# A change to a kernel

A Trainium2 kernel in Tile. Each change is traced through the code before it is run; then its result is given, and at the end why.

## The inputs

From the reference program:

~~~python
D_MODEL = 1024
BATCH = 1
SEQ = 1024
DEPTH = 2
N_Q_A = 8
N_KV_A = 2
HEAD_DIM_A = 64
W_A = N_Q_A * HEAD_DIM_A
W_KV_A = N_KV_A * HEAD_DIM_A
WINDOW = 128
BLOCK = 128
N_HEADS_B = 4
HEAD_DIM_B = 128
W_B = N_HEADS_B * HEAD_DIM_B
N_HEADS_C = 4
DK_C = 128
DV_C = 256
WK_C = N_HEADS_C * DK_C
WV_C = N_HEADS_C * DV_C
GATE_RANK = 16
GATE_TEMP = 16.0
N_MEM = 256
N_HEADS_M = 4
HEAD_DIM_M = 128
W_M = N_HEADS_M * HEAD_DIM_M
CHUNK = 16
EPS = 1e-6
MASK_VALUE = -1e30
MIN_GATE = 1e-30
N_EVEN = (DEPTH + 1) // 2
N_ODD = DEPTH // 2
EVEN_SIZES = (W_A, W_KV_A, W_KV_A, W_A, W_B, W_B, W_B, W_B, W_B, W_M, W_M)
ODD_SIZES = (WK_C, WK_C, WV_C, WV_C, GATE_RANK, GATE_RANK, W_M, W_M)
EVEN_IN = sum(EVEN_SIZES)
ODD_IN = sum(ODD_SIZES)
MIX_EVEN = W_A + W_B + W_M
MIX_ODD = WV_C + W_M
kernel_name = "hybrid_bidir_swa_hgrn2_gla_mem"
_drawn_inputs = setup_inputs
def setup_inputs(seed: int = 0) -> dict:
    key = jax.random.key(seed)
    ks = jax.random.split(key, 18)
    nrm = lambda k, shape, scale: jax.random.normal(k, shape, jnp.float32) * scale
    return {
        "x": nrm(ks[0], (BATCH, SEQ, D_MODEL), 1.0),
        "mem": nrm(ks[1], (BATCH, N_MEM, D_MODEL), 1.0),
        "norm_even": 1.0 + nrm(ks[2], (N_EVEN, D_MODEL), 0.02),
        "w_in_even": nrm(ks[3], (N_EVEN, D_MODEL, EVEN_IN), D_MODEL ** -0.5),
        "sink": nrm(ks[4], (N_EVEN, N_Q_A), 0.5),
        "lb_param": nrm(ks[5], (N_EVEN, 2, W_B), 0.5),
        "hgrn_norm": 1.0 + nrm(ks[6], (N_EVEN, W_B), 0.02),
        "w_out_even": nrm(ks[7], (N_EVEN, MIX_EVEN, D_MODEL), MIX_EVEN ** -0.5),
        "norm_odd": 1.0 + nrm(ks[8], (N_ODD, D_MODEL), 0.02),
        "w_in_odd": nrm(ks[9], (N_ODD, D_MODEL, ODD_IN), D_MODEL ** -0.5),
        "w_gate_up": nrm(ks[10], (N_ODD, 2, GATE_RANK, WK_C), GATE_RANK ** -0.5),
        "b_gate": nrm(ks[11], (N_ODD, 2, WK_C), 0.1),
        "gla_norm": 1.0 + nrm(ks[12], (N_ODD, WV_C), 0.02),
        "w_out_odd": nrm(ks[13], (N_ODD, MIX_ODD, D_MODEL), MIX_ODD ** -0.5),
        "mem_norm": 1.0 + nrm(ks[14], (D_MODEL,), 0.02),
        "w_mem_kv": nrm(ks[15], (DEPTH, D_MODEL, 2 * W_M), D_MODEL ** -0.5),
        "final_norm": 1.0 + nrm(ks[16], (D_MODEL,), 0.02),
    }
def setup_inputs(seed=0):
    import zlib
    import numpy as np
    out = dict(_drawn_inputs(seed))
    spreads = {}
    factors = {'norm_even': 4.539,
     'sink': 8.0,
     'hgrn_norm': 6.768,
     'norm_odd': 3.461,
     'b_gate': 3.184,
     'gla_norm': 6.894,
     'mem_norm': 8.0,
     'final_norm': 2.858}
    for name, (base, spread) in spreads.items():
        noise = np.random.default_rng([zlib.crc32(name.encode()), seed]).standard_normal(out[name].shape)
        drawn = base * np.exp(spread * noise) if base else spread * noise
        out[name] = __import__('jax').numpy.asarray(drawn.astype(out[name].dtype))
    for name, factor in factors.items():
        out[name] = (out[name] * factor).astype(out[name].dtype)
    return out
~~~

## The kernel

This version passes the check below.

~~~python
import math
from contextlib import ExitStack
import concourse.bass as bass
import concourse.tile as tile
from concourse import mybir
from concourse.masks import make_identity
from concourse._compat import with_exitstack
F32 = mybir.dt.float32
F32R = mybir.dt.float32r
I32 = mybir.dt.int32
AF = mybir.ActivationFunctionType
ALU = mybir.AluOpType
AX = mybir.AxisListType
PSUM = bass.MemoryType.PSUM
P = 128
D = 1024
SEQ = 1024
NT = SEQ // P
KT = D // P
EPS = 1e-6
NMEM = 256
MASK = -1e30
def sub(a, off, dims):
    return bass.AP(tensor=a.tensor, offset=a.offset + off, ap=[a.ap[0]] + [list(d) for d in dims])
def f32(a):
    return a.bitcast(F32)
@with_exitstack
def tile_kernel(ctx, tc, x, mem, norm_even, w_in_even, sink, lb_param, hgrn_norm, w_out_even,
                norm_odd, w_in_odd, w_gate_up, b_gate, gla_norm, w_out_odd,
                mem_norm, w_mem_kv, final_norm, out):
    nc = tc.nc
    x, mem, out = x[0], mem[0], out[0]
    w_in = [w_in_even[0], w_in_odd[0]]
    w_out = [w_out_even[0], w_out_odd[0]]
    cp = ctx.enter_context(tc.tile_pool(name="cp", bufs=1))
    sb = ctx.enter_context(tc.tile_pool(name="sb", bufs=1))
    pp = ctx.enter_context(tc.tile_pool(name="pp", bufs=1, space=PSUM))
    dp = ctx.enter_context(tc.tile_pool(name="dp", bufs=1, space=bass.MemoryType.DRAM))
    BUFS = dict(hT=4, wr=2, wh=3, wl=3, big=2, t8=3, i4=4, s4=4, ms=3, xi=2, t2=3, sf=4, sm=7, sm5=2, tsm=2)
    PTAG = dict(mm="mm", lv="lv", at="at", so="so", u="lv", kt="at")
    PBUFS = dict(mm=2, lv=2, at=2, so=2)
    n_ = [0]
    def st(shape, tag, dt=F32):
        n_[0] += 1
        return sb.tile(shape, dt, tag=tag, name=f"{tag}_{n_[0]}", bufs=BUFS[tag])
    def pt(tag, shape=(P, 512)):
        n_[0] += 1
        tag = PTAG[tag]
        return pp.tile(list(shape), F32, tag=tag, name=f"p{tag}_{n_[0]}", bufs=PBUFS[tag])
    ident = cp.tile([P, P], F32, name="ident", tag="ident")
    make_identity(nc, ident)
    NV = 52
    vrow = st([NV, P], "t2")
    V_NE, V_NO, V_MN, V_HN, V_GN, V_LB, V_BG = 0, 8, 16, 24, 28, 36, 44
    for off, src, n in ((V_NE, norm_even[0], 8), (V_NO, norm_odd[0], 8), (V_MN, mem_norm, 8),
                        (V_HN, hgrn_norm[0], 4), (V_GN, gla_norm[0], 8)):
        nc.gpsimd.dma_start(vrow[off:off + n, :], src.rearrange("(a p) -> a p", p=P))
    nc.gpsimd.dma_start(vrow[V_LB:V_LB + 8, :], lb_param[0].rearrange("d (a p) -> (d a) p", p=P))
    nc.gpsimd.dma_start(vrow[V_BG:V_BG + 8, :], b_gate[0].rearrange("d (a p) -> (d a) p", p=P))
    vps = pt("so", (P, NV))
    nc.tensor.transpose(vps, vrow, ident[:NV, :NV])
    vec = cp.tile([P, NV], F32, name="vec", tag="vec")
    nc.vector.tensor_copy(vec, vps)
    lbv = vec[:, V_LB:V_LB + 8]
    lbt = cp.tile([P, 4, 8], F32, name="lbt", tag="lbt")
    lbx, lbe, lblo, lb1 = (lbt[:, i, :] for i in range(4))
    nc.vector.tensor_tensor(lbx, lbv, lbv, ALU.max)
    nc.vector.tensor_tensor(lbx, lbv, lbx, ALU.subtract)
    nc.scalar.activation(lbe, lbx, AF.Exp)
    nc.vector.reciprocal(lbx, lbe)
    nc.vector.tensor_tensor(lbe, lbe, lbx, ALU.mult)
    nc.vector.tensor_tensor(lblo, lbe, lbe, ALU.subtract)
    nc.vector.tensor_scalar(lb1, lblo, -1.0, 1.0, ALU.mult, ALU.add)
    mi = cp.tile([P, 2, 32], I32, name="mi", tag="mi")
    nc.gpsimd.iota(mi[:, 0, :], pattern=[[0, 32]], base=0, channel_multiplier=1)
    nc.gpsimd.iota(mi[:, 1, :], pattern=[[1, 32]], base=0, channel_multiplier=0)
    nc.vector.tensor_tensor(mi[:, 0, :], mi[:, 0, :], mi[:, 1, :], ALU.bitwise_xor)
    nc.vector.tensor_scalar(mi[:, 0, :], mi[:, 0, :], 31, None, ALU.bitwise_and)
    masks = {}
    for w in (16, 8, 4, 2, 1):
        m = cp.tile([P, 32], I32, name=f"mask{w}", tag=f"mask{w}")
        if w < 16:
            nc.vector.tensor_scalar(mi[:, 1, :], mi[:, 0, :], float(w), None, ALU.is_ge)
            nc.vector.tensor_scalar(m, mi[:, 0, :], float(2 * w), None, ALU.is_lt)
            nc.vector.tensor_tensor(m, m, mi[:, 1, :], ALU.mult)
        else:
            nc.vector.tensor_scalar(m, mi[:, 0, :], float(w), None, ALU.is_lt)
        masks[w] = m
    qsc = cp.tile([P, 4], F32, name="qsc", tag="qsc")
    nsl = cp.tile([P, 8], F32, name="nsl", tag="nsl")
    skr = cp.tile([P, 8], F32, name="skr", tag="skr")
    sks = cp.tile([P, 8], F32, name="sks", tag="sks")
    nc.gpsimd.dma_start(skr, sink[0:1, :].to_broadcast([P, 8]) if hasattr(sink, "to_broadcast") else sink[0].partition_broadcast(P))
    for h in range(8):
        g, kv = h % 4, h // 4
        nc.gpsimd.memset(qsc[64 * kv:64 * kv + 64, g:g + 1], 0.125 * 2.0 ** (h + 1))
        nc.gpsimd.memset(nsl[:, h:h + 1], -(2.0 ** -(h + 1)))
        nc.vector.tensor_scalar(sks[:, h:h + 1], skr[:, h:h + 1], 2.0 ** (h + 1), None, ALU.mult)
    def rsqrt(ss, n, scale):
        w = st([P, 3, 8], "sm")
        a, y, t = (w[:, i, :n] for i in range(3))
        nc.vector.tensor_scalar(a, ss, scale, EPS, ALU.mult, ALU.add)
        ti = t.bitcast(I32)
        nc.vector.tensor_scalar(ti, a.bitcast(I32), 1, None, ALU.logical_shift_right)
        nc.vector.tensor_scalar(y.bitcast(I32), ti, -1, 0x5F3759DF, ALU.mult, ALU.add)
        for _ in range(3):
            nc.vector.tensor_tensor(t, y, y, ALU.mult)
            nc.vector.scalar_tensor_tensor(t, t, -0.5, a, ALU.mult, ALU.mult)
            nc.vector.scalar_tensor_tensor(y, t, 1.5, y, ALU.add, ALU.mult)
        return y
    def load(dst, src):
        return tc.keep_in_program_order(nc.sync.dma_start(dst, src))
    def half(th):
        return slice(th * 512, th * 512 + 512)
    def split_w(raw, hi, lo):
        nc.scalar.copy(hi, raw)
        nc.vector.tensor_tensor(lo, raw, f32(hi), ALU.subtract)
    def load_fm(w, cols):
        n = sum(c[1] for c in cols)
        raw = st([P, KT, n], "wr")
        o = 0
        for c0, m in cols:
            load(raw[:, :, o:o + m], w[:, c0:c0 + m].rearrange("(k p) c -> p k c", p=P))
            o += m
        hi, lo = st([P, KT, n], "wh", F32R), st([P, KT, n], "wl", F32R)
        split_w(raw, hi, lo)
        return hi, lo, n
    def load_tm(w, c0, n=256):
        r = []
        for kh in range(2):
            raw = st([P, KT // 2, n], "wr")
            load(raw, w[kh * 512:kh * 512 + 512, c0:c0 + n].rearrange("(k p) c -> p k c", p=P))
            hi, lo = st([P, KT // 2, n], "wh", F32R), st([P, KT // 2, n], "wl", F32R)
            split_w(raw, hi, lo)
            r.append((hi, lo))
        return r
    def mm3(ps, items):
        last = len(items) - 1
        for i, (ah, al, bh, bl) in enumerate(items):
            nc.tensor.matmul(ps, ah, bh, start=(i == 0), stop=False)
            nc.tensor.matmul(ps, ah, bl, start=False, stop=False)
            nc.tensor.matmul(ps, al, bh, start=False, stop=(i == last))
    class Unit:
        def __init__(self, load, run):
            self.load, self.run = load, run
    def then(run):
        return Unit(None, run)
    def proj_fm(w, cols, hT, cb):
        box = []
        def run():
            hi, lo, n = box[0]
            for th in range(len(hT)):
                hh, hl = hT[th]
                ps = pt("mm")[:n, :hh.shape[-1]]
                mm3(ps, [(hi[:, k, :], lo[:, k, :], hh[:, k, :], hl[:, k, :]) for k in range(KT)])
                cb(th, ps)
        return Unit(lambda: box.append(load_fm(w, cols)), run)
    def proj_tm(w, c0, hT, cb, n=256, nt=NT):
        box = []
        def run(t0):
            r = box[0]
            for t in range(t0, min(t0 + 4, nt)):
                ps = pt("mm")[:, :n]
                hh, hl = hT[t // 4]
                ts = slice((t % 4) * P, (t % 4) * P + P)
                mm3(ps, [(hh[:, k, ts], hl[:, k, ts], r[k // 4][0][:, k % 4, :], r[k // 4][1][:, k % 4, :])
                         for k in range(KT)])
                cb(t, ps)
        yield Unit(lambda: box.append(load_tm(w, c0, n)), lambda: run(0))
        if nt > 4:
            yield then(lambda: run(4))
    def norm_T(tiles, gv, hh, hl):
        n = len(tiles)
        ss = st([P, 8], "sm")
        xn = []
        for i, xt in enumerate(tiles):
            if i % 2 == 0:
                x2 = st([P, 2, D], "t8")
            xn.append(x2[:, i % 2, :])
            nc.scalar.activation(xn[i], xt, AF.Square, accum_out=ss[:, i:i + 1])
        y = rsqrt(ss[:, :n], n, 1.0 / D)
        for i, xt in enumerate(tiles):
            nc.vector.tensor_scalar(xn[i], xt, y[:, i:i + 1], None, ALU.mult)
        for k in range(KT):
            ps = pt("so")
            for i in range(n):
                nc.tensor.transpose(ps[:, i * P:(i + 1) * P], xn[i][:, k * P:(k + 1) * P], ident)
            pv = ps[:, :n * P]
            g = vec[:, gv + k:gv + k + 1]
            nc.scalar.activation(hh[:, k, :], pv, AF.Identity, scale=g)
            nc.vector.scalar_tensor_tensor(hl[:, k, :], pv, g, f32(hh[:, k, :]), ALU.mult, ALU.subtract)
    def new_hT(l):
        return [tuple(st([P, KT, 512], "hT", F32R) for i in range(2)) for th in range(2)]
    N = SEQ
    def scan(X, f, q, cq, kf, kb, ksum, V, dv, done):
        KF, QB, QF, KB = range(4)
        kf(X[:, KF, :])
        kb(X[:, KB, :])
        for s, d in ((QF, 0), (QB, 1)):
            if cq == 1.0:
                nc.vector.tensor_tensor(X[:, s, :], q, f[:, d, :], ALU.mult)
            else:
                nc.vector.scalar_tensor_tensor(X[:, s, :], q, cq, f[:, d, :], ALU.mult, ALU.mult)
        Xa = X[:, 0, :]
        acc = {}
        lv = pt("lv", (P, 256))
        ks = ksum()
        for c in range(NT):
            for r in range(4):
                o = c * P + r * 32
                nc.tensor.matmul(lv[r * 32:r * 32 + 32, c * 32:c * 32 + 32], ks[:, o:o + 32], q[:, o:o + 32],
                                 start=True, stop=True)
        acc = st([P, 256], "sf")
        nc.scalar.copy(acc, lv)
        yield
        T, m = f[:, 0, :], 1
        tt = 1024
        ats = None
        AT = None
        while m < 128:
            nb = N // (2 * m)
            if m <= 16:
                kh = st([P, N], "s4")
                nc.scalar.copy(kh.rearrange("p (b h j) -> p b h j", h=2, j=m),
                               sub(Xa, 0, [[2 * m, nb], [3 * N + m, 2], [1, m]]))
                if m < 16:
                    lv = pt("lv", (P, 256))
                else:
                    ats = [pt("at") for _ in range(2)]
                for c in range(NT):
                    for r in range(4):
                        o = c * P + r * 32
                        if m < 16:
                            dst = lv[r * 32:r * 32 + 32, c * 32:c * 32 + 32]
                        else:
                            a0 = (c % 4) * P + r * 32
                            dst = ats[c // 4][r * 32:r * 32 + 32, a0:a0 + 32]
                        nc.tensor.matmul(dst, kh[:, o:o + 32],
                                         sub(Xa, QB * N + o, [[2 * m, 16 // m], [N + m, 2], [1, m]]),
                                         start=True, stop=True)
                if m < 16:
                    nc.vector.copy_predicated(acc.rearrange("p (c j) -> p c j", j=32),
                                              masks[m][:].unsqueeze(1).to_broadcast([P, NT, 32]),
                                              lv.rearrange("p (c j) -> p c j", j=32))
            else:
                for c in range(NT):
                    for r in range(4):
                        o = c * P + r * 32
                        left = r % 2 == 0 if m == 32 else r < 2
                        if m == 32:
                            t0 = (r + 1) * 32 if left else (r - 1) * 32
                        else:
                            t0 = 64 if left else 0
                        a0 = (c % 4) * P + t0
                        ksl, qsl = (KF, QF) if left else (KB, QB)
                        nc.tensor.matmul(ats[c // 4][r * 32:r * 32 + 32, a0:a0 + m], X[:, ksl, o:o + 32],
                                         X[:, qsl, c * P + t0:c * P + t0 + m], start=True, stop=True)
            for s0, xo, to in ((0, 0, 1), (2, m, 0)):
                xv = sub(Xa, s0 * N + xo, [[N, 2], [2 * m, nb], [1, m]])
                tv = sub(T, to, [[tt, 2], [2, nb], [0, m]])
                nc.vector.tensor_tensor(xv, xv, tv, ALU.mult)
            T2 = st([P, 2, nb], "s4" if nb > 256 else ("t2" if nb > 128 else ("sf" if nb > 64 else "tsm")))
            nc.vector.tensor_tensor(T2, sub(T, 0, [[tt, 2], [2, nb]]), sub(T, 1, [[tt, 2], [2, nb]]), ALU.mult)
            T, tt = T2[:, 0, :], nb
            m *= 2
            yield
        AT = st([P, NT, P], "s4")
        for i in range(2):
            nc.scalar.copy(AT[:, 4 * i:4 * i + 4, :].rearrange("p c t -> p (c t)"), ats[i])
        for r in range(4):
            rs = slice(r * 32, r * 32 + 32)
            nc.vector.copy_predicated(AT[rs, :, rs], masks[16][rs, :].unsqueeze(1).to_broadcast([32, NT, 32]),
                                      acc[rs, :].rearrange("p (c j) -> p c j", j=32))
        yield
        def keysT(sl, g):
            ps = pt("kt")
            for i in range(4):
                c = 4 * g + i
                nc.tensor.transpose(ps[:, i * P:(i + 1) * P], X[:, sl, c * P:(c + 1) * P], ident)
            kT = st([P, 4, P], "t2")
            nc.scalar.copy(kT.rearrange("p c t -> p (c t)"), ps)
            return kT
        nsb = 1024 // dv
        SB = [st([P, nsb, dv], "s4") for _ in range(NT // nsb)]
        def Sb(c):
            return SB[c // nsb][:, c % nsb, :]
        kT = None
        for c in range(NT - 1, 0, -1):
            if c % 4 == 3:
                kT = keysT(KB, c // 4)
            u = pt("u")
            nc.tensor.matmul(u[:, :dv], kT[:, c % 4, :], V(c), start=True, stop=True)
            if c == NT - 1:
                nc.vector.tensor_copy(Sb(c - 1), u[:, :dv])
            else:
                nc.vector.scalar_tensor_tensor(Sb(c - 1), Sb(c), T2[:, 1, c:c + 1], u[:, :dv],
                                               ALU.mult, ALU.add)
        yield
        Sf = None
        no = 512 // dv
        kT = ps = None
        for c in range(NT):
            g, i = c // 4, c % 4
            if i == 0:
                kT = keysT(KF, g)
            if c % no == 0:
                ob = st([P, no, dv], "t2")
                ss = st([P, 8], "sm")
            cs = slice(c * P, (c + 1) * P)
            po = pt("so")
            ops = [(AT[:, c, :], V(c))]
            if c > 0:
                ops.append((X[:, QF, cs], Sf))
            if c < NT - 1:
                ops.append((X[:, QB, cs], Sb(c)))
            for j, (a, b) in enumerate(ops):
                nc.tensor.matmul(po[:, :dv], a, b, start=(j == 0), stop=(j == len(ops) - 1))
            if c < NT - 1:
                u = pt("u")
                nc.tensor.matmul(u[:, :dv], kT[:, i, :], V(c), start=True, stop=True)
                S2 = st([P, dv], "sf")
                if c == 0:
                    nc.vector.tensor_copy(S2, u[:, :dv])
                else:
                    nc.vector.scalar_tensor_tensor(S2, Sf, T2[:, 0, c:c + 1], u[:, :dv], ALU.mult, ALU.add)
                Sf = S2
            oi = c % no
            nc.scalar.activation(ob[:, oi, :], po[:, :dv], AF.Square, accum_out=ss[:, oi:oi + 1])
            nc.scalar.copy(ob[:, oi, :], po[:, :dv])
            if oi == no - 1:
                y = rsqrt(ss[:, :no], no, 1.0 / dv)
                for n in range(no):
                    nc.vector.tensor_scalar(ob[:, n, :], ob[:, n, :], y[:, n:n + 1], None, ALU.mult)
                for j in range(dv // P):
                    ps = pt("kt", (P, no * P))
                    for n in range(no):
                        nc.tensor.transpose(ps[:, n * P:(n + 1) * P], ob[:, n, j * P:(j + 1) * P], ident)
                    done(j, slice((c + 1 - no) * P, (c + 1) * P), ps)
            if c % 2 == 1:
                yield
    def mem_norm_T():
        tiles = []
        for i in range(2):
            mt = st([P, D], "i4")
            load(mt, mem[i * P:(i + 1) * P, :])
            tiles.append(mt)
        mT = st([P, 2, KT, NMEM], "big", F32R)
        norm_T(tiles, V_MN, mT[:, 0], mT[:, 1])
        return mT[:, 0], mT[:, 1]
    def mem_kv(l, mT):
        kvt = st([P, 2, N], "t8")
        for h in range(4):
            yield proj_fm(w_mem_kv[l], [(h * P, P)], [mT],
                          lambda th, ps, h=h: nc.scalar.copy(kvt[:, 0, h * NMEM:(h + 1) * NMEM], ps))
        for j in range(2):
            yield from proj_tm(w_mem_kv[l], 512 + 256 * j, [mT], lambda t, ps, j=j: nc.scalar.copy(
                kvt[:, 1, t * 512 + 256 * j:t * 512 + 256 * j + 256], ps), nt=2)
        yield then(lambda: nc.gpsimd.dma_start(kv_dram[l], kvt))
    def mem_attn(h, qT, kT, vv, dst):
        for th in range(2):
            PT = [st([P, 512], "t2") for _ in range(2)]
            pst = [pt("at") for _ in range(2)]
            for hf in range(2):
                s2 = pt("lv", (P, 2, NMEM))
                for i in range(2):
                    t = 4 * th + 2 * hf + i
                    nc.tensor.matmul(s2[:, i, :], qT[:, t * P:(t + 1) * P], kT[:, h, :], start=True, stop=True)
                nm = st([P, 3, 2], "sm")
                nc.vector.tensor_reduce(nm[:, 0, :], s2, AX.X, ALU.max, negate=True)
                pr = st([P, 2, NMEM], "t2")
                for i in range(2):
                    nc.scalar.activation(pr[:, i, :], s2[:, i, :], AF.Exp, bias=nm[:, 0, i:i + 1],
                                         accum_out=nm[:, 1, i:i + 1])
                nc.vector.reciprocal(nm[:, 2, :], nm[:, 1, :])
                for i in range(2):
                    nc.vector.tensor_scalar(pr[:, i, :], pr[:, i, :], nm[:, 2, i:i + 1], None, ALU.mult)
                for i in range(2):
                    for b in range(2):
                        c0 = (2 * hf + i) * P
                        nc.tensor.transpose(pst[b][:, c0:c0 + P], pr[:, i, b * P:(b + 1) * P], ident)
            nc.scalar.copy(PT[0], pst[0])
            nc.vector.tensor_copy(PT[1], pst[1])
            po = pt("so")
            for b in range(2):
                nc.tensor.matmul(po, vv[:, b, h * P:(h + 1) * P], PT[b], start=(b == 0), stop=(b == 1))
            nc.vector.tensor_copy(dst[:, half(th)], po)
            yield
    def win_bias():
        db = st([P, 384], "t2")
        di = st([P, 384], "t2", I32)
        dm = st([P, 384], "t2")
        nc.gpsimd.iota(di, pattern=[[-1, 384]], base=128, channel_multiplier=1)
        nc.vector.tensor_copy(db, di)
        nc.vector.tensor_scalar(dm, db, -1.0, None, ALU.mult)
        nc.vector.tensor_tensor(db, db, dm, ALU.min)
        nc.vector.tensor_scalar(dm, db, -128.0, MASK, ALU.is_lt, ALU.mult)
        nc.vector.tensor_tensor(db, db, dm, ALU.add)
        return db
    def win_attn(qA, kT, va, dst):
        db = win_bias()
        for qt in range(NT):
            b0, b1 = max(qt - 1, 0), min(qt + 1, NT - 1)
            nk = (b1 - b0 + 1) * P
            d0 = (b0 - qt + 1) * P
            qs = slice(qt * P, (qt + 1) * P)
            sm = st([P, 5, 8], "sm5")
            mx, sums, bia, es, ri = (sm[:, i, :] for i in range(5))
            prs = []
            for kv in range(2):
                ks = slice(64 * kv, 64 * kv + 64)
                pr = [st([P, 2, 384], "s4") for _ in range(2)]
                pr = [pr[g // 2][:, g % 2, :] for g in range(4)]
                prs.append(pr)
                for g in range(4):
                    h = 4 * kv + g
                    s = pt("lv")
                    nc.tensor.matmul(s[:, :nk], qA[g][ks, qs], kT[ks, b0 * P:b0 * P + nk], start=True, stop=True)
                    nc.vector.tensor_tensor_reduce(out=pr[g][:, :nk], in0=s[:, :nk], in1=db[:, d0:d0 + nk], scale=1.0,
                                                   scalar=sks[:, h:h + 1], op0=ALU.add, op1=ALU.max,
                                                   accum_out=mx[:, h:h + 1])
                hs = slice(4 * kv, 4 * kv + 4)
                nc.vector.tensor_tensor(bia[:, hs], mx[:, hs], nsl[:, hs], ALU.mult)
                nc.vector.tensor_tensor(es[:, hs], bia[:, hs], skr[:, hs], ALU.add)
                nc.scalar.activation(es[:, hs], es[:, hs], AF.Exp)
                for g in range(4):
                    h = 4 * kv + g
                    nc.scalar.activation(pr[g][:, :nk], pr[g][:, :nk], AF.Exp, bias=bia[:, h:h + 1],
                                         scale=2.0 ** -(h + 1), accum_out=sums[:, h:h + 1])
                nc.vector.tensor_tensor(ri[:, hs], sums[:, hs], es[:, hs], ALU.add)
                nc.vector.reciprocal(ri[:, hs], ri[:, hs])
                for g in range(4):
                    h = 4 * kv + g
                    nc.vector.tensor_scalar(pr[g][:, :nk], pr[g][:, :nk], ri[:, h:h + 1], None, ALU.mult)
            po = pt("so")
            nb = b1 - b0 + 1
            for kv in range(2):
                for b in range(nb):
                    ps = pt("at")
                    for g in range(4):
                        nc.tensor.transpose(ps[:, g * P:(g + 1) * P], prs[kv][g][:, b * P:(b + 1) * P], ident)
                    PT = st([P, 512], "t2")
                    (nc.scalar.copy if b != 1 else nc.vector.tensor_copy)(PT, ps)
                    nc.tensor.matmul(po[64 * kv:64 * kv + 64, :], va[:, b0 + b, 64 * kv:64 * kv + 64], PT,
                                     start=(b == 0), stop=(b == nb - 1))
            nc.vector.tensor_copy(dst[:, :, qs], po.rearrange("p (g t) -> p g t", g=4))
            yield
    def split_mix(mixes, t):
        ml = []
        for mx in mixes:
            for kh in range(2):
                src = mx[:, 2 * kh:2 * kh + 2, t * P:(t + 1) * P]
                ms = st([P, 2, 2, P], "ms", F32R)
                nc.scalar.copy(ms[:, 0], src)
                nc.vector.tensor_tensor(ms[:, 1], src, f32(ms[:, 0]), ALU.subtract)
                ml.append(ms)
        return ml
    def group_out(load_rows, mix, xin, xout):
        ws = []
        def load_w(nh):
            r = []
            for kh in range(2):
                raw = st([P, 2, 512], "wr")
                load_rows(raw, kh, nh)
                hi, lo = st([P, 2, 512], "wh", F32R), st([P, 2, 512], "wl", F32R)
                split_w(raw, hi, lo)
                r.append((hi, lo))
            ws.append(r)
        def run(nh, t0):
            r = ws[nh]
            for t in range(t0, t0 + 2):
                ml = split_mix([mix], t)
                xt = st([P, 512], "xi")
                load(xt, xin(t)[:, nh * 512:nh * 512 + 512])
                ps = pt("mm")
                mm3(ps, [(ml[k // 2][:, 0, k % 2, :], ml[k // 2][:, 1, k % 2, :], r[k // 2][0][:, k % 2, :],
                          r[k // 2][1][:, k % 2, :]) for k in range(4)])
                nc.vector.tensor_tensor(xt, ps, xt, ALU.add)
                nc.gpsimd.dma_start(xout(t)[:, nh * 512:nh * 512 + 512], xt)
        loads = {(0, 0): 0, (0, 4): 1}
        for nh in range(2):
            for t0 in range(0, NT, 2):
                w = loads.get((nh, t0))
                yield Unit(None if w is None else lambda w=w: load_w(w), lambda nh=nh, t0=t0: run(nh, t0))
    def last_out(load_rows, mixes, xin, finish):
        tiles = []
        for nh in range(2):
            hi, lo = st([P, KT, 512], "hT", F32R), st([P, KT, 512], "hT", F32R)
            for kh in range(4):
                raw = st([P, 2, 512], "wr")
                load_rows[kh // 2](raw, kh % 2, nh)
                split_w(raw, hi[:, 2 * kh:2 * kh + 2, :], lo[:, 2 * kh:2 * kh + 2, :])
            for t in range(NT):
                if nh == 0:
                    xt = st([P, D], "i4" if t < 4 else "s4")
                    load(xt, xin(t))
                    tiles.append(xt)
                ml = split_mix(mixes, t)
                ps = pt("mm")
                mm3(ps, [(ml[k // 2][:, 0, k % 2, :], ml[k // 2][:, 1, k % 2, :], hi[:, k, :], lo[:, k, :])
                         for k in range(KT)])
                xs = tiles[t][:, nh * 512:nh * 512 + 512]
                nc.vector.tensor_tensor(xs, ps, xs, ALU.add)
                if nh == 1:
                    finish(t, tiles)
    def x_dram(name):
        xs = [dp.tile([P, D], F32, name=f"{name}_{t}", tag=f"{name}_{t}") for t in range(NT)]
        return lambda t: xs[t]
    side = []
    done_ = [0]
    cur = [None]
    def side_step():
        while True:
            if cur[0] is None:
                if not side:
                    return False
                cur[0] = side.pop(0)
            try:
                next(cur[0])
                return True
            except StopIteration:
                cur[0] = None
                done_[0] += 1
    def until(n):
        while done_[0] < n and side_step():
            pass
    def chain(*gs):
        for g in gs:
            yield from g
    def weave(main, k):
        ready = []
        def flush():
            while ready:
                u = ready.pop(0)
                u.run()
                for _ in range(k):
                    side_step()
        for u in main:
            if isinstance(u, int):
                flush()
                until(u)
                continue
            if u.load is not None:
                u.load()
            flush()
            ready.append(u)
        flush()
    def rows_plain(l, r0):
        def fn(raw, kh, nh):
            a = r0 + kh * 256
            load(raw, w_out[l][a:a + 256, nh * 512:nh * 512 + 512].rearrange("(k p) c -> p k c", p=P))
        return fn
    def rows_win(raw, kh, nh):
        for kv in range(2):
            a = 256 * kv + 128 * kh
            load(raw[64 * kv:64 * kv + 64, :, :],
                 w_out[0][a:a + 128, nh * 512:nh * 512 + 512].rearrange("(k p) c -> p k c", p=64))
    def x_tile(t):
        return x[t * P:(t + 1) * P, :]
    def x_norm(hT):
        for th in range(2):
            tiles = []
            for i in range(4):
                xt = st([P, D], "i4")
                load(xt, x_tile(4 * th + i))
                tiles.append(xt)
            norm_T(tiles, V_NE, *hT[th])
            yield
    def gate(l, cols, hT, mix, j):
        def cb(th, ps):
            tmp = st([P, 512], "t2")
            nc.scalar.activation(tmp, ps, AF.Silu)
            ds = mix[0][:, j, half(th)]
            nc.vector.tensor_tensor(ds, ds, tmp, ALU.mult)
        return proj_fm(w_in[l], cols, hT, cb)
    def m_queries(l, hT, c_q, mix):
        kvt = st([P, 2, N], "t8")
        load(kvt, kv_dram[l])
        kT = kvt[:, 0, :].rearrange("p (h s) -> p h s", h=4)
        vv = kvt[:, 1, :].rearrange("p (t c) -> p t c", t=2)
        def attn(h, q):
            if mix[0] is None:
                mix[0] = mix_tile()
            yield from mem_attn(h, q, kT, vv, mix[0][:, h, :])
        for hp in range(2):
            qT = st([P, 2, N], "t8")
            for j in range(2):
                h = 2 * hp + j
                yield proj_fm(w_in[l], [(c_q + h * P, P)], hT, lambda th, ps, q=qT, j=j: nc.scalar.mul(
                    q[:, j, half(th)], ps, 128.0 ** -0.5))
                yield then(lambda h=h, q=qT[:, j, :]: side.append(attn(h, q)))
    def mix_tile():
        return st([P, 4, N], "big")
    O_QA, O_KA, O_GA, O_QB, O_ZF, O_ZB, O_IB, O_GB, O_QM, O_GM = (
        0, 512, 768, 1280, 1792, 2304, 2816, 3328, 3840, 4352)
    W0 = w_in[0]
    hT = new_hT(0)
    kv_dram = [dp.tile([P, 2, N], F32, name=f"kv{l}", tag=f"kv{l}") for l in range(2)]
    mT = mem_norm_T()
    xg = x_norm(hT)
    def start():
        for l in range(2):
            yield then(lambda: next(xg))
            yield from mem_kv(l, mT)
    mixA, mixB, mixM = [None], [None], [None]
    XB = [None]
    def b_head(h, V):
        q, f = st([P, N], "i4"), st([P, 2, N], "t8")
        kr = [st([P, N], "i4") for _ in range(2)]
        yield proj_fm(W0, [(O_QB + h * P, P)], hT, lambda th, ps: nc.scalar.activation(q[:, half(th)], ps, AF.Silu))
        for d, o in ((0, O_ZF), (1, O_ZB)):
            def cb(th, ps, d=d):
                lo, l1 = lblo[:, 4 * d + h:4 * d + h + 1], lb1[:, 4 * d + h:4 * d + h + 1]
                fs = f[:, d, half(th)]
                nc.scalar.activation(fs, ps, AF.Sigmoid)
                nc.scalar.activation(kr[d][:, half(th)], ps, AF.Sigmoid, scale=-1.0)
                nc.vector.tensor_scalar(fs, fs, l1, lo, ALU.mult, ALU.add)
                nc.vector.tensor_scalar(fs, fs, 1e-30, None, ALU.max)
            yield proj_fm(W0, [(o + h * P, P)], hT, cb)
        def fill(d):
            l1 = lb1[:, 4 * d + h:4 * d + h + 1]
            return lambda dst: nc.vector.tensor_scalar(dst, kr[d], l1, None, ALU.mult)
        def ksum():
            k = st([P, N], "s4")
            nc.vector.tensor_tensor(k, XB[0][:, 0, :], XB[0][:, 3, :], ALU.add)
            return k
        def done(j_, cs, ps):
            if mixB[0] is None:
                mixB[0] = mix_tile()
            nc.scalar.activation(mixB[0][:, h, cs], ps, AF.Identity, scale=vec[:, V_HN + h:V_HN + h + 1])
        def go():
            if XB[0] is None:
                XB[0] = st([P, 4, N], "big")
            side.append(scan(XB[0], f, q, 1.0, fill(0), fill(1), ksum, V, P, done))
        yield then(go)
    def even_main():
        for pair in range(2):
            Vt = st([P, NT, 256], "t8")
            yield from proj_tm(W0, O_IB + 256 * pair, hT, lambda t, ps, Vt=Vt: nc.vector.tensor_copy(Vt[:, t, :], ps))
            for j in range(2):
                yield from b_head(2 * pair + j, lambda c, j=j, Vt=Vt: Vt[:, c, 128 * j:128 * j + 128])
        yield 2
        for h in range(2):
            yield gate(0, [(O_GB + h * P, P)], hT, mixB, h)
        kva = st([P, 2, N], "t8")
        kT, va = kva[:, 0, :], kva[:, 1, :].rearrange("p (t c) -> p t c", c=P)
        kps = [None]
        def kv_cb(t, ps):
            nc.scalar.copy(va[:, t, :], ps[:, P:2 * P])
            if t % 4 == 0:
                kps[0] = st([P, 4, P], "t2")
            nc.scalar.copy(kps[0][:, t % 4, :], ps[:, 0:P])
            if t % 4 == 3:
                pk = pt("so")
                for i in range(4):
                    nc.tensor.transpose(pk[:, i * P:(i + 1) * P], kps[0][:, i, :], ident)
                nc.vector.tensor_copy(kT[:, half(t // 4)], pk)
        yield from proj_tm(W0, O_KA, hT, kv_cb)
        qA = []
        for g in range(4):
            qA.append(st([P, N], "i4"))
            yield proj_fm(W0, [(O_QA + g * 64, 64), (O_QA + 256 + g * 64, 64)], hT,
                          lambda th, ps, g=g: nc.scalar.activation(qA[g][:, half(th)], ps, AF.Identity,
                                                                   scale=qsc[:, g:g + 1]))
        yield 4
        for h in range(2, 4):
            yield gate(0, [(O_GB + h * P, P)], hT, mixB, h)
        mixA[0] = mix_tile()
        side.append(win_attn(qA, kT, va, mixA[0]))
        x1 = x_dram("x1")
        yield from group_out(rows_plain(0, 512), mixB[0], x_tile, x1)
        yield from m_queries(0, hT, O_QM, mixM)
        yield 5
        for g in range(4):
            yield gate(0, [(O_GA + g * 64, 64), (O_GA + 256 + g * 64, 64)], hT, mixA, g)
        for h in range(4):
            yield 6 + h
            yield gate(0, [(O_GM + h * P, P)], hT, mixM, h)
        def finish(t, tiles):
            nc.gpsimd.dma_start(x2(t), tiles[t])
            if t % 4 == 3:
                th = t // 4
                hT1.append((st([P, KT, 512], "hT", F32R), st([P, KT, 512], "hT", F32R)))
                norm_T(tiles[4 * th:4 * th + 4], V_NO, *hT1[th])
        yield then(lambda: last_out([rows_win, rows_plain(0, 1024)], [mixA[0], mixM[0]], x1, finish))
    hT1 = []
    x2 = x_dram("x2")
    weave(chain(start(), even_main()), 3)
    O_QC, O_KC, O_VC, O_GC, O_R, O_QM1, O_GM1 = 0, 512, 1024, 2048, 3072, 3104, 3616
    W1 = w_in[1]
    wgr, wg = st([32, 2, 512], "s4"), st([96, 2, 512], "i4", F32R)
    nc.gpsimd.memset(wgr, 0.0)
    for d in range(2):
        nc.gpsimd.dma_start(wgr[16 * d:16 * d + 16, d, :], w_gate_up[0, d])
    nc.scalar.copy(wg[0:32], wgr)
    nc.scalar.copy(wg[32:64], wgr)
    nc.vector.tensor_tensor(wg[64:96], wgr, f32(wg[0:32]), ALU.subtract)
    rT = st([96, N], "i4", F32R)
    def r_cb(th, ps):
        hs = half(th)
        nc.scalar.copy(rT[0:32, hs], ps)
        nc.vector.tensor_tensor(rT[32:64, hs], ps, f32(rT[0:32, hs]), ALU.subtract)
        nc.scalar.copy(rT[64:96, hs], ps)
    XC = [None]
    mixC = [[None], [None]]
    mixM1 = [None]
    def c_head(h):
        q, k, f = st([P, N], "i4"), st([P, N], "i4"), st([P, 2, N], "t8")
        def decay(d):
            b = vec[:, V_BG + 4 * d + h:V_BG + 4 * d + h + 1]
            mn = []
            for th in range(2):
                ps = pt("mm")
                nc.tensor.matmul(ps, wg[:, d, h * P:(h + 1) * P], rT[:, half(th)], start=True, stop=True)
                mn.append(st([P, 512], "t2"))
                nc.vector.tensor_scalar(mn[th], ps, b, 0.0, ALU.add, ALU.min)
                nc.scalar.activation(f[:, d, half(th)], ps, AF.Abs, bias=b)
            fd = f[:, d, :]
            nc.scalar.activation(fd, fd, AF.Exp, scale=-1.0)
            nc.scalar.activation(fd, fd, AF.Ln, bias=1.0)
            for th in range(2):
                fs = f[:, d, half(th)]
                nc.vector.tensor_tensor(fs, mn[th], fs, ALU.subtract)
            nc.scalar.activation(fd, fd, AF.Exp, scale=1.0 / 16.0)
        yield then(lambda: decay(0))
        yield proj_fm(W1, [(O_QC + h * P, P)], hT1,
                      lambda th, ps: nc.scalar.mul(q[:, half(th)], ps, 2.0 * 128.0 ** -0.5))
        yield then(lambda: decay(1))
        yield proj_fm(W1, [(O_KC + h * P, P)], hT1, lambda th, ps: nc.scalar.copy(k[:, half(th)], ps))
        Vt = st([P, NT, 256], "t8")
        yield from proj_tm(W1, O_VC + 256 * h, hT1, lambda t, ps: nc.vector.tensor_copy(Vt[:, t, :], ps))
        def done(j, cs, ps):
            mix = mixC[h // 2]
            if mix[0] is None:
                mix[0] = mix_tile()
            gn = vec[:, V_GN + 2 * h + j:V_GN + 2 * h + j + 1]
            nc.scalar.activation(mix[0][:, 2 * (h % 2) + j, cs], ps, AF.Identity, scale=gn)
        def go():
            if XC[0] is None:
                XC[0] = st([P, 4, N], "big")
            side.append(scan(XC[0], f, q, 0.5, lambda dst: nc.scalar.copy(dst, k), lambda dst: nc.scalar.copy(dst, k),
                             lambda: k, lambda c: Vt[:, c, :], 256, done))
        yield then(go)
    n0 = done_[0] + (cur[0] is not None) + len(side)
    def c_gates(h):
        for j in range(2):
            yield gate(1, [(O_GC + h * 256 + j * P, P)], hT1, mixC[h // 2], 2 * (h % 2) + j)
    def odd_main():
        yield proj_fm(W1, [(O_R, 32)], hT1, r_cb)
        for h in range(3):
            yield from c_head(h)
        for h in range(2):
            yield n0 + h + 1
            yield from c_gates(h)
        x3 = x_dram("x3")
        yield from group_out(rows_plain(1, 0), mixC[0][0], x2, x3)
        yield from c_head(3)
        yield n0 + 3
        yield from c_gates(2)
        yield from m_queries(1, hT1, O_QM1, mixM1)
        yield n0 + 4
        yield from c_gates(3)
        for h in range(4):
            yield n0 + 5 + h
            yield gate(1, [(O_GM1 + h * P, P)], hT1, mixM1, h)
        fn = st([P, D], "t8")
        nc.gpsimd.dma_start(fn, final_norm.partition_broadcast(P))
        def finish(t, tiles):
            xt = tiles[t]
            ss = st([P, 8], "sm")
            xn = st([P, D], "t8")
            nc.scalar.activation(xn, xt, AF.Square, accum_out=ss[:, 0:1])
            y = rsqrt(ss[:, 0:1], 1, 1.0 / D)
            nc.vector.scalar_tensor_tensor(xn, xt, y[:, 0:1], fn, ALU.mult, ALU.mult)
            nc.sync.dma_start(out[t * P:(t + 1) * P, :], xn)
        yield then(lambda: last_out([rows_plain(1, 512), rows_plain(1, 1024)], [mixC[1][0], mixM1[0]], x3, finish))
    weave(odd_main(), 3)
_INS = ['x', 'mem', 'norm_even', 'w_in_even', 'sink', 'lb_param', 'hgrn_norm', 'w_out_even', 'norm_odd', 'w_in_odd',
        'w_gate_up', 'b_gate', 'gla_norm', 'w_out_odd', 'mem_norm', 'w_mem_kv', 'final_norm']
_OUTS = [((1, 1024, 1024), 'float32')]
def kernel(**inputs):
    import numpy as _np
    import concourse.bacc as _bacc
    import concourse.tile as _tile
    from concourse import mybir as _mybir
    from concourse.bass_utils import run_bass_kernel_spmd as _run
    nc = _bacc.Bacc("TRN2", target_bir_lowering=False, num_devices=1)
    arrays, args = {}, []
    for name in _INS:
        a = _np.ascontiguousarray(inputs[name])
        arrays[f"in_{name}_dram"] = a
        args.append(nc.dram_tensor(f"in_{name}_dram", a.shape, _mybir.dt.from_np(a.dtype), kind="ExternalInput").ap())
    for i, (shape, dtype) in enumerate(_OUTS):
        dt = _mybir.dt.from_np(_np.dtype(dtype))
        args.append(nc.dram_tensor(f"out_{i}_dram", shape, dt, kind="ExternalOutput").ap())
    with _tile.TileContext(nc) as tc:
        tile_kernel(tc, *args)
    r = _run(nc, [arrays], core_ids=[0])
    return r.results[0]["out_0_dram"]
~~~

## The check

Each version is built for the chip and then run in the instruction-level simulator with its race detector on. The run must end, and the outputs must be finite and agree with the reference within bounds. A version can fail by a data race, a semaphore race, a deadlock, NaN or inf, wrong values, a read of memory that it has not written, or a refusal by the build. The simulator fills memory that was never written with NaN and refuses most reads of bytes that still belong to an earlier tile. Tile gives a tile its slot at its first write; tiles of one tag take their slots in the order in which the code first writes them, while other ready work may be reordered; a deadlock over slots is found when the kernel is built.

## Change 1, to the kernel above

~~~diff
--- before.py
+++ after.py
@@ -38,7 +38,7 @@
     dp = ctx.enter_context(tc.tile_pool(name="dp", bufs=1, space=bass.MemoryType.DRAM))
     BUFS = dict(hT=4, wr=2, wh=3, wl=3, big=2, t8=3, i4=4, s4=4, ms=3, xi=2, t2=3, sf=4, sm=7, sm5=2, tsm=2)
     PTAG = dict(mm="mm", lv="lv", at="at", so="so", u="lv", kt="at")
-    PBUFS = dict(mm=2, lv=2, at=2, so=2)
+    PBUFS = dict(mm=3, lv=1, at=2, so=2)
     n_ = [0]
     def st(shape, tag, dt=F32):
         n_[0] += 1
@@ -153,7 +153,8 @@
                 hh, hl = hT[th]
                 ps = pt("mm")[:n, :hh.shape[-1]]
                 mm3(ps, [(hi[:, k, :], lo[:, k, :], hh[:, k, :], hl[:, k, :]) for k in range(KT)])
-                cb(th, ps)
+                with tc.high_priority():
+                    cb(th, ps)
         return Unit(lambda: box.append(load_fm(w, cols)), run)
     def proj_tm(w, c0, hT, cb, n=256, nt=NT):
         box = []
@@ -165,7 +166,8 @@
                 ts = slice((t % 4) * P, (t % 4) * P + P)
                 mm3(ps, [(hh[:, k, ts], hl[:, k, ts], r[k // 4][0][:, k % 4, :], r[k // 4][1][:, k % 4, :])
                          for k in range(KT)])
-                cb(t, ps)
+                with tc.high_priority():
+                    cb(t, ps)
         yield Unit(lambda: box.append(load_tm(w, c0, n)), lambda: run(0))
         if nt > 4:
             yield then(lambda: run(4))
@@ -684,7 +686,7 @@
         yield then(lambda: last_out([rows_win, rows_plain(0, 1024)], [mixA[0], mixM[0]], x1, finish))
     hT1 = []
     x2 = x_dram("x2")
-    weave(chain(start(), even_main()), 3)
+    weave(chain(start(), even_main()), 5)
     O_QC, O_KC, O_VC, O_GC, O_R, O_QM1, O_GM1 = 0, 512, 1024, 2048, 3072, 3104, 3616
     W1 = w_in[1]
     wgr, wg = st([32, 2, 512], "s4"), st([96, 2, 512], "i4", F32R)
@@ -709,7 +711,7 @@
             b = vec[:, V_BG + 4 * d + h:V_BG + 4 * d + h + 1]
             mn = []
             for th in range(2):
-                ps = pt("mm")
+                ps = pt("so")
                 nc.tensor.matmul(ps, wg[:, d, h * P:(h + 1) * P], rT[:, half(th)], start=True, stop=True)
                 mn.append(st([P, 512], "t2"))
                 nc.vector.tensor_scalar(mn[th], ps, b, 0.0, ALU.add, ALU.min)
@@ -773,7 +775,7 @@
             nc.vector.scalar_tensor_tensor(xn, xt, y[:, 0:1], fn, ALU.mult, ALU.mult)
             nc.sync.dma_start(out[t * P:(t + 1) * P, :], xn)
         yield then(lambda: last_out([rows_plain(1, 512), rows_plain(1, 1024)], [mixC[1][0], mixM1[0]], x3, finish))
-    weave(odd_main(), 3)
+    weave(odd_main(), 4)
 _INS = ['x', 'mem', 'norm_even', 'w_in_even', 'sink', 'lb_param', 'hgrn_norm', 'w_out_even', 'norm_odd', 'w_in_odd',
         'w_gate_up', 'b_gate', 'gla_norm', 'w_out_odd', 'mem_norm', 'w_mem_kv', 'final_norm']
 _OUTS = [((1, 1024, 1024), 'float32')]
~~~

### Trace

1. The diff, in order:
- PSUM tag counts: `mm` 2→3, `lv` 2→1; `at` and `so` stay at 2. Tag `u` maps to `lv`, `kt` to `at`.
- `proj_fm`: `cb(th, ps)` moves under `tc.high_priority()`. Same operands.
- `proj_tm`: the same for `cb(t, ps)`.
- First `weave`: 3→5 side steps after each unit.
- `decay`: its PSUM tile moves from tag `mm` to `so`, shape [128, 512] F32.
- Second `weave`: 3→4 side steps.

2. PSUM space. Each tile is at most 512 F32, one 2 KiB bank. 3+1+2+2 = 8 banks, and the Trainium skill's PSUM page gives 8 per partition. It fits.

3. Does any code hold two `lv` tiles at once? In `scan`, the first `lv` is drained by `nc.scalar.copy(acc, lv)` before the yield. For m = 1, 2, 4, 8 each `lv` is drained by `copy_predicated`. Each `u` is read by its `tensor_copy` or `scalar_tensor_tensor` before the next `u`. `mem_attn` finishes reading one `s2` before the next, and `win_attn` reads each `s` in its own `tensor_tensor_reduce`. Only one side generator is current at a time. One slot suffices.

4. `decay` on `so`: written by one matmul with `start=True, stop=True`, read by `tensor_scalar` and by `activation` with `AF.Abs`, both engines that may read PSUM. Side steps consume their own `po` before yielding. No `so` tile is carried over a yield, so this closes.

5. Does `high_priority` remove a dependency? The callback reads `ps` after the matmuls write it; Tile tracks that access whatever the priority. The callback's SBUF tiles stay in tag order. No unordered access follows from it.

6. First weave with 5 steps. Tag `big` has 2 slots. Order: `mT`, `XB`, `mixB`, `mixA`, `mixM`. The readers of `mT` are all emitted before `XB`. `yield 4` completes all four scans before `mixA`. `mixM` is first written by a `mem_attn` generator appended from `m_queries`, whose units run after `group_out` has emitted the last reads of `mixB`. That holds for any k. `yield 9` (6 + h for h = 3) ends all nine generators (4 scans, 1 window, 4 memory), so `n0` = 9.

7. Second weave: steps of one `scan`. Yields: 1 after `acc`, 7 for m = 1..64, 1 after `AT`, 1 after the backward loop, 4 in the forward loop at c = 1, 3, 5, 7. That is 14 steps. With dv = 256, `no` = 2, so `done` is first called in step 11 (c = 0, 1); step 12 is c = 2, 3; step 13 starts `keysT(KF, 1)` at c = 4.

8. Progress with k = 4. `c_head` has 7 units, the last being `go`. After `go` of head 0 come 4 steps plus 6 × 4, so 28 steps; scan 0 ends before `go` of head 1, and scan 1 likewise before head 2. Thus `yield n0 + 1` and `yield n0 + 2` advance nothing beyond their flush. For scan 2: steps 1–4 after `go`, 5–8 after gate(0,0), 9–12 after gate(0,1), 13 and 14 after gate(1,0). Then gate(1,1) is emitted, then `group_out`.

9. Which `big` tiles does this meet? `XC` holds a slot, since head 3 still uses `XC[0]`. `mixC[0]` holds the other. Step 11 calls `done` for h = 2, and `mixC[h // 2]` is `mixC[1]`, a third tile. Its first write must wait for `mixC[0]` to be released. The accessors of `mixC[0]` still to come at that point are gate(1,0), gate(1,1) and the eight `group_out` units over `mixC[0][0]`.

10. Is that wait satisfiable? In step 11 the transposes of `ob` for j = 0 and j = 1 fill both `at` slots; each is freed only by its `nc.scalar.activation(mix[0]...)`, which waits for `mixC[1]`. Step 12 first-writes its second `ob` in `t2`, but its transposes need `at` and stall. Tag `t2` (3 slots) then holds `kT` of group 0 (matmuls at c = 2 and c = 3 may finish and free it) and that `ob`.

11. gate(1,0) comes next in `t2` order: its two `tmp` tiles can use a free slot. Then step 13 has `kT = st([P, 4, P], "t2")`, first written by `nc.scalar.copy(..., ps)` from `ps = pt("kt")`, an `at` tile. That `at` tile follows the `at` tiles of step 12, behind both slots held in step 10, so this `kT` cannot be first-written. Steps 13 and 14 also place two `ob` tiles in `t2`.

12. gate(1,1) has `tmp = st([P, 512], "t2")`, after those in the code. Tiles of one tag are first written in code order, so `tmp` waits for `kT` of step 13. The cycle: `mixC[1]` waits for the release of `mixC[0]`; that waits for gate(1,1); its `tmp` waits for `kT`; that waits for an `at` slot; that waits for the write to `mixC[1]`. High priority on the callback cannot pass a slot that is not assigned.

13. Cross-check with k = 3 in the version that passes. After `go` steps 1–3, gate(0,0) 4–6, gate(0,1) 7–9, gate(1,0) 10–12, gate(1,1) then 13 and 14. There `tmp` of gate(1,1) precedes step 13's `kT` in tag order and takes a free `t2` slot; `group_out` uses `wr`, `wh`, `wl`, `ms`, `xi` and `mm` only, so `mixC[0]` is released. The count agrees with that version building, and shows the margin was one unit.

14. Weighing: the PSUM retagging, the priority blocks and the first weave close. The second weave puts step 13 of scan 2 ahead of gate(1,1), and the cycle of step 12 rests on tag order rather than timing, so it is met on every schedule. The forecast is a slot deadlock found at build.

Verdict before the run: it deadlocks (chance of passing: 5 in 100).

### Result

The version deadlocked.

~~~text
DeadlockException: Deadlock detected!
Tile big_1484_10729 (needed by I-10730, InstActivation from kernel.py::738) is waiting for a slot of tag 'big' of pool 'sb' (bufs=2); all of that tag's slots are held by big_1193_8379, big_1249_8854.
Tile pat_1495_10772 (needed by I-10773, InstMatmult from kernel.py::339) is waiting for a slot of tag 'at' of pool 'pp' (bufs=2); all of that tag's slots are held by pat_1483_10726, pat_1485_10731.
Tile pso_1522_10902 (needed by I-10903, InstMatmult from kernel.py::319) is waiting for a slot of tag 'so' of pool 'pp' (bufs=2); all of that tag's slots are held by pso_1511_10857, pso_1514_10867.
Tile xi_1555_11080 (needed by I-11081, InstDMACopy from kernel.py::112) is waiting for a slot of tag 'xi' of pool 'sb' (bufs=2); all of that tag's slots are held by xi_1541_11022, xi_1545_11045.
Tile wh_1551_11070 (needed by I-11072, InstTensorCopy from kernel.py::116) is waiting for a slot of tag 'wh' of pool 'sb' (bufs=3); all of that tag's slots are held by wh_1530_10950, wh_1533_10956, wh_1548_11064.
If the tiles on a line above must be live at the same time, raise bufs= for their tag or give some of them another tag.
  line 797, in kernel: with _tile.TileContext(nc) as tc:
~~~

## Trying a fix

Steps 9 to 12 found this fault. `big_1484_10729` is `mixC[1]`, first written by `done` at line 738; `pat_1483_10726` and `pat_1485_10731` are step 11's two transposes. The waits on `so`, `xi` and `wh` follow. A repair must emit `gate(1,1)` before step 13's `kT`.

~~~diff
--- before.py
+++ after.py
@@ -751,7 +751,7 @@
         for h in range(3):
             yield from c_head(h)
-        for h in range(2):
-            yield n0 + h + 1
-            yield from c_gates(h)
+            if h > 0:
+                yield n0 + h
+                yield from c_gates(h - 1)
         x3 = x_dram("x3")
         yield from group_out(rows_plain(1, 0), mixC[0][0], x2, x3)
~~~

Head 0's gates now follow head 1, where scan 0 has ended. After scan 2's `go` come steps 1-4, then 5-8 after gate(1,0) and 9-12 after gate(1,1), so both gates precede step 11. `group_out` takes no `t2`, `at` or `so` tile and can release `mixC[0]`. The counts of 5 and 4 and all retagging stay. Scan 1 now meets gates before head 2; its `kT` spans no unit boundary. A fault hidden later, with one `lv` bank, remains the risk. Chance of passing: 86 in 100.

The patched version passed the check.

The run confirms that moving head 0's gates ahead of head 2, which leaves head 1's gates before step 11 of scan 2, removes the deadlock with both new counts, 5 and 4, kept; the patched version was not run on a chip. "A repair must emit `gate(1,1)` before step 13's `kT`" is too strong: another tag for the gate's `tmp` would also break that `t2` link, untried. The patch breaks the cycle itself; its price is that head 2 starts two units later in the order of the code.

## Why change 1 failed

The rule that decides the case comes from the check above: tiles of one tag are first written in code order. An access that must come before the release of a slot cannot stand, in another tag, behind a tile that waits for that same slot, directly or through a further tag.

Before the change, `weave(odd_main(), 3)` put gate(1,1) ahead of step 13, so its `tmp` was already past `t2`. That protection was only placement; nothing in the code stated it.

On a chip. The build stops while the instructions are being ordered, so no program exists and nothing reaches a chip.

The trace in hindsight. The forecast was right, by the real cause. Steps 7 to 12 decided it, and their counts of side steps hold.

The message confirms the `big` and `at` waits of steps 9 and 10. The `t2` link of steps 11 and 12 has no line of its own and rests on the stated tag-order rule; the passing run, which moved gates ahead of scan 2's late steps, agrees with it.

Steps 2 to 6 named no fault. The patched version keeps the new `PBUFS`, the priority blocks and the first `weave`, and it passed, so together they do no harm that the check finds; none of them was tested alone.

To carry over. When a change alters how many side steps are interleaved per unit, recount which unit each new tile's first write falls after. Check that no remaining access of the tile it must replace, and nothing that such an access waits for, stands in another shared tag behind a tile that waits for the new one.
